# PSUM placement and cross-engine ordering of the stabiliser columns and scores in the mLSTM head, first head and later heads

A Trainium2 kernel in raw Bass, reviewed for correctness before it was run.

## The reference

~~~python
import math
import jax, jax.numpy as jnp
from jax import lax
import numpy as np
D_MODEL = 2048
BATCH = 1
SEQ = 256
DEPTH = 2
DEC_BATCH = 8
DEC_SEQ = 8
PAST_LEN = 2048
PAGE_SIZE = 128
N_META = 16
EPS = 1e-6
MLSTM_HEADS = 4
MLSTM_DV = D_MODEL // MLSTM_HEADS
MLSTM_DK = MLSTM_DV // 2
MLSTM_CHUNK = 64
QK_WIDTH = MLSTM_HEADS * MLSTM_DK
V_WIDTH = MLSTM_HEADS * MLSTM_DV
MLSTM_IN_WIDTH = 2 * QK_WIDTH + 2 * V_WIDTH + 2 * MLSTM_HEADS
POOL_WINDOWS = (2, 4, 8, 16)
POOL_GROUPS = len(POOL_WINDOWS)
POOL_GROUP_DIM = D_MODEL // POOL_GROUPS
POOL_PAD = max(POOL_WINDOWS) - 1
D_FF = (8 * D_MODEL // 3 + 127) // 128 * 128
CONV_WIDTH = 3
CONV_PAD = CONV_WIDTH - 1
N_MLSTM_LAYERS = (DEPTH + 1) // 2
N_POOL_LAYERS = DEPTH // 2
kernel_name = 'mlstm_pool_hybrid_decode_step'
def rms_norm(x, g):
    xf = x.astype(jnp.float32)
    y = xf * lax.rsqrt(jnp.mean(xf * xf, axis=-1, keepdims=True) + EPS)
    return (y * g.astype(jnp.float32)).astype(x.dtype)
def mlstm_chunk(carry, inp):
    C, n, m = carry
    q, k, v, ig, lf = inp
    L = q.shape[2]
    b = jnp.cumsum(lf, axis=-1)
    causal = jnp.tril(jnp.ones((L, L), dtype=bool))
    d = jnp.where(causal, b[..., :, None] - b[..., None, :] + ig[..., None, :], -jnp.inf)
    inter = b + m[..., None]
    m_t = jnp.maximum(inter, jnp.max(d, axis=-1))
    w_inter = jnp.exp(inter - m_t)
    s = jnp.einsum('bhtk,bhsk->bhts', q, k) * jnp.exp(d - m_t[..., None])
    num = w_inter[..., None] * jnp.einsum('bhtk,bhkv->bhtv', q, C) + jnp.einsum('bhts,bhsv->bhtv', s, v)
    den = w_inter * jnp.einsum('bhtk,bhk->bht', q, n) + jnp.sum(s, axis=-1)
    h = num / jnp.maximum(jnp.abs(den), jnp.exp(-m_t))[..., None]
    m_new = m_t[..., -1]
    decay_prev = jnp.exp(b[..., -1] + m - m_new)
    w_k = jnp.exp(b[..., -1:] - b + ig - m_new[..., None])
    wk = w_k[..., None] * k
    C_new = decay_prev[..., None, None] * C + jnp.einsum('bhsk,bhsv->bhkv', wk, v)
    n_new = decay_prev[..., None] * n + jnp.sum(wk, axis=2)
    return (C_new, n_new, m_new), h
def mlstm_scan(q, k, v, ig, lf, state):
    B, H, S, _ = q.shape
    L = math.gcd(S, MLSTM_CHUNK)
    nc = S // L
    def split(a):
        a = a.reshape(a.shape[:2] + (nc, L) + a.shape[3:])
        return jnp.moveaxis(a, 2, 0)
    state, h = lax.scan(mlstm_chunk, state, (split(q), split(k), split(v), split(ig), split(lf)))
    h = jnp.moveaxis(h, 0, 2).reshape(B, H, S, MLSTM_DV)
    return h, state
def mlstm_mixer(u, w_in, b_gate, g_out, w_out, state, lead):
    B, S, _ = u.shape
    f32 = jnp.float32
    proj = u @ w_in
    q, k, v, o, gates = jnp.split(proj, [QK_WIDTH, 2 * QK_WIDTH, 2 * QK_WIDTH + V_WIDTH, 2 * QK_WIDTH + 2 * V_WIDTH], axis=-1)
    def heads(a, dh):
        return a.reshape(B, S, MLSTM_HEADS, dh).transpose(0, 2, 1, 3).astype(f32)
    q = heads(q, MLSTM_DK) * (MLSTM_DK ** -0.5)
    k = heads(k, MLSTM_DK)
    v = heads(v, MLSTM_DV)
    gates = (gates.astype(f32) + b_gate.astype(f32)).transpose(0, 2, 1)
    ig = gates[:, :MLSTM_HEADS]
    lf = jax.nn.log_sigmoid(gates[:, MLSTM_HEADS:])
    state = tuple(s.astype(f32) for s in state)
    if lead > 0:
        h0, state = mlstm_scan(q[:, :, :lead], k[:, :, :lead], v[:, :, :lead], ig[:, :, :lead], lf[:, :, :lead], state)
        h1, state = mlstm_scan(q[:, :, lead:], k[:, :, lead:], v[:, :, lead:], ig[:, :, lead:], lf[:, :, lead:], state)
        h = jnp.concatenate([h0, h1], axis=2)
    else:
        h, state = mlstm_scan(q, k, v, ig, lf, state)
    h = h * lax.rsqrt(jnp.mean(h * h, axis=-1, keepdims=True) + EPS)
    h = h.transpose(0, 2, 1, 3).reshape(B, S, V_WIDTH) * g_out.astype(f32)
    h = h * jax.nn.sigmoid(o.astype(f32))
    return h.astype(u.dtype) @ w_out, state
def pool_mixer(u, buf, pos0, w_pool, scale):
    B, S, D = u.shape
    f32 = jnp.float32
    ext = jnp.concatenate([buf.astype(f32), u.astype(f32)], axis=1)
    cs = jnp.concatenate([jnp.zeros((B, 1, D), f32), jnp.cumsum(ext, axis=1)], axis=1)
    end = cs[:, POOL_PAD + 1:]
    pos = pos0 + jnp.arange(S)
    groups = []
    for gi, w in enumerate(POOL_WINDOWS):
        sl = slice(gi * POOL_GROUP_DIM, (gi + 1) * POOL_GROUP_DIM)
        start = cs[:, POOL_PAD + 1 - w:POOL_PAD + 1 - w + S, sl]
        cnt = jnp.minimum(w, pos + 1).astype(f32)[None, :, None]
        groups.append((end[..., sl] - start) / cnt)
    pooled = jnp.concatenate(groups, axis=-1) - ext[:, POOL_PAD:]
    y = jnp.einsum('bsgc,gcd->bsgd', pooled.reshape(B, S, POOL_GROUPS, POOL_GROUP_DIM), w_pool.astype(f32))
    y = y.reshape(B, S, D) * scale.astype(f32)
    return y.astype(u.dtype), ext[:, -POOL_PAD:].astype(u.dtype)
def conv_ffn(u, buf, w_up, conv_w, conv_b, w_down):
    S = u.shape[1]
    g, a = jnp.split(u @ w_up, 2, axis=-1)
    ext = jnp.concatenate([buf.astype(g.dtype), g], axis=1)
    gc = conv_b + sum(conv_w[j] * ext[:, j:j + S] for j in range(CONV_WIDTH))
    h = jax.nn.silu(gc) * a
    return h @ w_down, ext[:, -CONV_PAD:]
def trunk(x, st_C, st_n, st_m, st_pool, st_conv, lead, pos0, norm_mix, norm_ffn, norm_final,
          w_mlstm_in, b_mlstm_gate, g_mlstm_out, w_mlstm_out, w_pool, pool_scale, w_up, conv_w, conv_b, w_down):
    new_C, new_n, new_m, new_pool, new_conv = [], [], [], [], []
    for layer in range(DEPTH):
        j = layer // 2
        u = rms_norm(x, norm_mix[layer])
        if layer % 2 == 0:
            y, (C, n, m) = mlstm_mixer(u, w_mlstm_in[j], b_mlstm_gate[j], g_mlstm_out[j], w_mlstm_out[j],
                                       (st_C[j], st_n[j], st_m[j]), lead)
            new_C.append(C)
            new_n.append(n)
            new_m.append(m)
        else:
            y, pbuf = pool_mixer(u, st_pool[j], pos0, w_pool[j], pool_scale[j])
            new_pool.append(pbuf)
        x = x + y.astype(x.dtype)
        u = rms_norm(x, norm_ffn[layer])
        y, cbuf = conv_ffn(u, st_conv[layer], w_up[layer], conv_w[layer], conv_b[layer], w_down[layer])
        new_conv.append(cbuf)
        x = x + y.astype(x.dtype)
    out = rms_norm(x, norm_final)
    return (out, jnp.stack(new_C), jnp.stack(new_n), jnp.stack(new_m), jnp.stack(new_pool), jnp.stack(new_conv))
def setup_inputs(seed: int = 0) -> dict:
    key = jax.random.key(seed)
    ks = jax.random.split(key, 24)
    nrm = jax.random.normal
    H = MLSTM_HEADS
    x_prompt = nrm(ks[0], (BATCH, SEQ, D_MODEL), jnp.float32)
    x_sample = nrm(ks[1], (DEC_BATCH, DEC_SEQ, D_MODEL), jnp.float32)
    state_mlstm_C = 0.5 * nrm(ks[2], (N_MLSTM_LAYERS, DEC_BATCH, H, MLSTM_DK, MLSTM_DV), jnp.float32)
    state_mlstm_n = nrm(ks[3], (N_MLSTM_LAYERS, DEC_BATCH, H, MLSTM_DK), jnp.float32)
    state_mlstm_m = nrm(ks[4], (N_MLSTM_LAYERS, DEC_BATCH, H), jnp.float32)
    state_pool = nrm(ks[5], (N_POOL_LAYERS, DEC_BATCH, POOL_PAD, D_MODEL), jnp.float32)
    state_ffn_conv = nrm(ks[6], (DEPTH, DEC_BATCH, CONV_PAD, D_FF), jnp.float32)
    meta_tokens = nrm(ks[7], (N_META, D_MODEL), jnp.float32)
    norm_mix = 1.0 + 0.02 * nrm(ks[8], (DEPTH, D_MODEL), jnp.float32)
    norm_ffn = 1.0 + 0.02 * nrm(ks[9], (DEPTH, D_MODEL), jnp.float32)
    norm_final = 1.0 + 0.02 * nrm(ks[10], (D_MODEL,), jnp.float32)
    w_mlstm_in = nrm(ks[11], (N_MLSTM_LAYERS, D_MODEL, MLSTM_IN_WIDTH), jnp.float32) * D_MODEL ** -0.5
    f_bias = jnp.linspace(3.0, 6.0, H, dtype=jnp.float32)
    b_mlstm_gate = jnp.concatenate([0.1 * nrm(ks[12], (N_MLSTM_LAYERS, H), jnp.float32),
                                    f_bias + 0.1 * nrm(ks[13], (N_MLSTM_LAYERS, H), jnp.float32)], axis=-1)
    g_mlstm_out = 1.0 + 0.02 * nrm(ks[14], (N_MLSTM_LAYERS, V_WIDTH), jnp.float32)
    w_mlstm_out = nrm(ks[15], (N_MLSTM_LAYERS, V_WIDTH, D_MODEL), jnp.float32) * V_WIDTH ** -0.5
    w_pool = nrm(ks[16], (N_POOL_LAYERS, POOL_GROUPS, POOL_GROUP_DIM, POOL_GROUP_DIM), jnp.float32) * POOL_GROUP_DIM ** -0.5
    pool_scale = 1.0 + 0.02 * nrm(ks[17], (N_POOL_LAYERS, D_MODEL), jnp.float32)
    w_up = nrm(ks[18], (DEPTH, D_MODEL, 2 * D_FF), jnp.float32) * D_MODEL ** -0.5
    conv_w = nrm(ks[19], (DEPTH, CONV_WIDTH, D_FF), jnp.float32) * CONV_WIDTH ** -0.5
    conv_b = 0.01 * nrm(ks[20], (DEPTH, D_FF), jnp.float32)
    w_down = nrm(ks[21], (DEPTH, D_FF, D_MODEL), jnp.float32) * D_FF ** -0.5
    return {'x_prompt': x_prompt, 'x_sample': x_sample,
            'state_mlstm_C': state_mlstm_C, 'state_mlstm_n': state_mlstm_n, 'state_mlstm_m': state_mlstm_m,
            'state_pool': state_pool, 'state_ffn_conv': state_ffn_conv,
            'meta_tokens': meta_tokens, 'norm_mix': norm_mix, 'norm_ffn': norm_ffn, 'norm_final': norm_final,
            'w_mlstm_in': w_mlstm_in, 'b_mlstm_gate': b_mlstm_gate, 'g_mlstm_out': g_mlstm_out,
            'w_mlstm_out': w_mlstm_out, 'w_pool': w_pool, 'pool_scale': pool_scale,
            'w_up': w_up, 'conv_w': conv_w, 'conv_b': conv_b, 'w_down': w_down}
def reference(x_prompt, x_sample, state_mlstm_C, state_mlstm_n, state_mlstm_m, state_pool, state_ffn_conv,
              meta_tokens, norm_mix, norm_ffn, norm_final, w_mlstm_in, b_mlstm_gate, g_mlstm_out, w_mlstm_out,
              w_pool, pool_scale, w_up, conv_w, conv_b, w_down):
    f32 = jnp.float32
    B = x_prompt.shape[0]
    H = MLSTM_HEADS
    weights = (norm_mix, norm_ffn, norm_final, w_mlstm_in, b_mlstm_gate, g_mlstm_out, w_mlstm_out,
               w_pool, pool_scale, w_up, conv_w, conv_b, w_down)
    meta = jnp.broadcast_to(meta_tokens.astype(x_prompt.dtype)[None], (B, N_META, D_MODEL))
    xp = jnp.concatenate([meta, x_prompt], axis=1)
    zC = jnp.zeros((N_MLSTM_LAYERS, B, H, MLSTM_DK, MLSTM_DV), f32)
    zn = jnp.zeros((N_MLSTM_LAYERS, B, H, MLSTM_DK), f32)
    zm = jnp.zeros((N_MLSTM_LAYERS, B, H), f32)
    zpool = jnp.zeros((N_POOL_LAYERS, B, POOL_PAD, D_MODEL), x_prompt.dtype)
    zconv = jnp.zeros((DEPTH, B, CONV_PAD, D_FF), x_prompt.dtype)
    yp, C_p, n_p, m_p, pool_p, conv_p = trunk(xp, zC, zn, zm, zpool, zconv, N_META, 0, *weights)
    y_prompt = yp[:, N_META:]
    y_sample, C_s, n_s, m_s, pool_s, conv_s = trunk(x_sample, state_mlstm_C, state_mlstm_n, state_mlstm_m,
                                                     state_pool, state_ffn_conv, 0, PAST_LEN, *weights)
    return (y_prompt, y_sample, C_p, n_p, m_p, pool_p, conv_p, C_s, n_s, m_s, pool_s, conv_s)
_drawn_inputs = setup_inputs
def setup_inputs(seed=0):
    import zlib
    import numpy as np
    out = dict(_drawn_inputs(seed))
    spreads = {}
    factors = {'norm_final': 8.175,
     'g_mlstm_out': 14.148,
     'pool_scale': 16.116,
     'conv_b': 23.887,
     'norm_ffn': 2.742}
    for name, (base, spread) in spreads.items():
        noise = np.random.default_rng([zlib.crc32(name.encode()), seed]).standard_normal(out[name].shape)
        drawn = base * np.exp(spread * noise) if base else spread * noise
        out[name] = __import__('jax').numpy.asarray(drawn.astype(out[name].dtype))
    for name, factor in factors.items():
        out[name] = (out[name] * factor).astype(out[name].dtype)
    return out
~~~

## The kernel before

This version failed with a data race:

~~~text
PsumBankConflict: PSUM bank conflict (core 0): PE WRITE(bank1) and the earlier DVE READ(bank1) both use PSUM bank 1, partitions 0-31, and nothing orders them: the earlier instruction is DVE instruction #73 and engine PE is only synchronized with DVE instructions through #71. Two engines may not access one 2048-byte PSUM bank within the same 32-partition quadrant at the same time, reads included and whether or not their bytes overlap (here partitions 0-127 on DVE and 0-127 on PE): the bank is one single-ported RAM per partition and the hardware does not arbitrate. On trn2 the NEFF runs to completion and NRT reports TRAINIUM_NC_ERROR_TYPE_PSUM_COLLISION (NRT_EXEC_COMPLETED_WITH_ERR, code 1004), a colliding read can return corrupted data and a colliding Activation or DVE write is mostly dropped; measured for every pairing of a PE write, an Activation read or write and a DVE read or write in one block, clean across quadrants and across banks. Order the two with a semaphore wait, or put them on different banks. (neuron-cc's scheduler fences such pairs, in a pass concourse does not run; Tile serializes the accesses to each PSUM bank.)
Prior Instruction I-14265 : DVE TensorCopy wait:S[gcol_mm]>=1 out=[dt.float32@gcol_set:[[24, 128], [1, 24]]] in=[dt.float32@bank1_set+384:[[512, 128], [1, 24]]]  update:S[gcol_a]++1
[cut]
~~~

Parts that the change does not touch are left out, as marked.

~~~python
from contextlib import ExitStack
import concourse.bass as bass
from concourse import mybir
F32 = mybir.dt.float32
F32R = mybir.dt.float32r
ALU = mybir.AluOpType
ACT = mybir.ActivationFunctionType
P = 128
D = 2048
KT = D // P
META, SEQ = 16, 256
NP = META + SEQ
NB, NS = 8, 8
T = NP + NB * NS
H, DK, DV = 4, 256, 512
QK_W = H * DK
V_W = H * DV
EPS = 1e-6
F = 5504
FT = F // P
TOK = [(0, 128), (128, 128), (256, T - 256)]
TL = TOK[2][1]
PADW = 15
CW = 512
SLOTS = 4
TA = 3 * 128
STRIPS, PER = 4, 2
X0, X1, X2, XW = 0, NP, NP + NP - 128, NP + NP - 128 + 128
SPANS = [(0, P), (P - PADW, P), (2 * P - 2 * PADW, T - 2 * P + 2 * PADW)]
OUTS = [(META - 2, P), (P, 2 * P - PADW), (2 * P - PADW, T)]
WINDOWS = (2, 4, 8, 16)
GW = 2 + NP + NB * (2 + NS)
BIG = -1.0e38
PIECES = (slice(0, D // 4), slice(D // 4, D // 2), slice(D // 2, D))
C_HEAD = 3 * (KT // 2) + 4 * 2
C_FFN0 = H * C_HEAD
PASS_T = 8
N_PASS = FT // PASS_T
C_PASS = 4 * (KT // 2) + 4 * (PASS_T // 2)
TAIL_T = FT - N_PASS * PASS_T
C_TAIL = 2 * (KT // 2) + 4 * 2
C_POOL = C_FFN0 + N_PASS * C_PASS + C_TAIL
C_FFN1 = C_POOL + 4 * 2
HB = 2 * N_PASS + 1
C_END = C_FFN1 + N_PASS * C_PASS + C_TAIL
E_HEAD = 12 + 16
E_FFN0 = H * E_HEAD
E_PASS = 16 + 16
E_TAIL = 2 * TAIL_T + 16
E_POOL = E_FFN0 + N_PASS * E_PASS + E_TAIL
E_FFN1 = E_POOL + 16
E_END = E_FFN1 + N_PASS * E_PASS + E_TAIL
# ... lines 53 to 69 left out
def program(nc, I, O):
    with ExitStack() as ctx:
        def sb(name, shape, dt=F32):
            return ctx.enter_context(nc.sbuf_tensor(name, shape, dt))
        def sem(name):
            return ctx.enter_context(nc.semaphore(name))
        bank = [ctx.enter_context(nc.psum_tensor(f"bank{i}", [P, 512], F32)) for i in range(8)]
        SA, SB = bank[0:4], bank[4:8]
        YB = [SA[2], SA[3], SA[0], SA[1]] + SB
# ... lines 79 to 87 left out
        ones = sb("ones", [P, P])
        mask = sb("mask", [P, XW])
        par = sb("par", [P, 7 * KT])
        cpar = sb("cpar", [P, 2, 4, FT])
# ... lines 92 to 101 left out
        negeye = sb("negeye", [H, H])
        gcol = sb("gcol", [P, 3, 2, H])
        hcol = sb("hcol", [P, 3, 2])
        mb = sb("mb", [P, NB, H])
# ... lines 106 to 114 left out
        AREA = 16550
        area = sb("area", [P, AREA])
        def view(at, n, parts=P):
            assert at + n <= AREA
            return area[0:parts, at:at + n]
        at = 0
        qk = view(0, 4 * TA).rearrange("p (f t) -> p f t", t=TA)
        v = view(1536, 4 * TA).rearrange("p (f t) -> p f t", t=TA)
        hn = view(1536, 3 * DV).rearrange("p (s n) -> p s n", n=DV)
        hf = view(1536, 4 * T).rearrange("p (f t) -> p f t", t=T)
# ... lines 125 to 127 left out
        X = view(5184, XW)
        PS0 = view(5728, TA)
        PS1 = view(6112, 256)
        PS2 = view(6368, P)
        wkp = view(5728, 3 * DK).rearrange("p (s n) -> p s n", n=DK)
        wsum = view(6496, 6)
# ... lines 134 to 136 left out
        WI = view(8550, NB * NS)
        qm = view(14758, 2 * NB * 32).rearrange("p (k b n) -> p k b n", k=2, n=32)
        qn = view(15270, 2 * P).rearrange("p (k n) -> p k n", k=2)
        Cr = [view(at, 2 * DV).rearrange("p (k n) -> p k n", k=2)
              for at in [0] + [8614 + i * 2 * DV for i in range(6)] + [15526]]
        def owned(ap, n=32):
            return ap.rearrange("p (s c) -> p s c", c=n)[:, :, n - 16:]
# ... lines 144 to 154 left out
        E = view(0, 4 * GW).rearrange("p (f t) -> p f t", t=GW)
# ... lines 156 to 162 left out
        XT = [view(at, D, n) for at, (_, n) in zip((0, 3392, 5440), SPANS)]
        diag = view(7668, D).rearrange("p (k n) -> p k n", n=P)
        psto = view(7668, D, SPANS[2][1])
        band, mixer, at = [], [], 9716
        for (c0, c1), (_, n) in zip(OUTS, SPANS):
            for tables in (band, mixer):
                tables.append(view(at, 4 * (c1 - c0), n).rearrange("p (w n) -> p w n", w=4))
                at += 4 * (c1 - c0)
        past = view(at, 4 * (OUTS[2][1] - OUTS[2][0]), NB * PADW).rearrange("p (w n) -> p w n", w=4)
        pbuf = view(13000, D, NB * PADW)
        ytok = view(7668, 3 * D).rearrange("p (s n) -> p s n", n=D)
# ... lines 174 to 193 left out
        row_abs, row_exp, row_ln, rows_ready = sem("row_abs"), sem("row_exp"), sem("row_ln"), sem("rows_ready")
        gcol_mm, gcol_a, gcol_em = sem("gcol_mm"), sem("gcol_a"), sem("gcol_em")
        mrow_ready, mb_ready, mb_read = sem("mrow_ready"), sem("mb_ready"), sem("mb_read")
        x_exp, pm_ready, qm_ready = sem("x_exp"), sem("pm_ready"), sem("qm_ready")
        s_ready, kt_ready, ps_ready, ktok_ready = sem("s_ready"), sem("kt_ready"), sem("ps_ready"), sem("ktok_ready")
        sig_done, vt_ready, vtok_a, vtok_v = sem("sig_done"), sem("vt_ready"), sem("vtok_a"), sem("vtok_v")
        num_ready, den_ready, den_read = sem("num_ready"), sem("den_ready"), sem("den_read")
# ... lines 201 to 368 left out
        def _(pe):
            def split_products(out, kt, s, j, m, xhk, xlk, first, last):
# ... lines 371 to 373 left out
                return pe.matmul(out, wl, xhk, start=False, stop=last)
            def gemm(banks, c, k0, nkt, nt, xhi, xlo, c0, free=None, guard=None, fresh=None, amid=None):
                for i in range((nkt + 1) // 2):
                    if amid and i in amid:
                        amid[i]()
                    s = (k0 + i) % SLOTS
                    pe.wait_ge(lo_done, c + (k0 + i + 1))
# ... lines 381 to 421 left out
                m_.then_inc(gates_mm, 1)
            def row_scales():
                pe.wait_ge(rdiag_ready, 1)
                for s, (t0, n) in enumerate(TOK):
                    m_ = pe.matmul(SB[0][:, t0:t0 + n], ones[0:n, :], rdiag[0:n, s, 0:n], start=True, stop=True)
                m_.then_inc(rbc_mm, 1)
                pe.wait_ge(gates_read, 1)
                pe.matmul(SB[1][0:36, 0:T], pick[:, :], gsum, start=True, stop=True).then_inc(gates_sum, 1)
            def parameters():
                pe.wait_ge(in_tab, 16 * 7)
                for i in range(2):
                    for s in range(2):
                        at = (2 * i + s) * 2 * FT
                        m_ = pe.transpose(SB[2][:, at:at + 2 * FT], ctok[:, 2 * i + s, :], ident[0:2 * FT, 0:2 * FT])
                m_.then_inc(st_tr, 1)
                for k in range(2):
                    m_ = pe.transpose(SB[3][:, k * 32:(k + 1) * 32], ntok[:, k * P:(k + 1) * P], ident[0:32, 0:32])
                m_.then_inc(st_tr, 1)
            pe.wait_ge(consts, 1)
            pe.wait_ge(in_par, 16 * 5)
            pe.transpose(SB[3][:, 0:7 * KT], ptok, ident[0:7 * KT, 0:7 * KT]).then_inc(st_tr, 1)
            to_features(0)
            def sum_squares(out, k):
                pe.wait_ge(ssq_ready, k)
                pe.matmul(out, ones[:, :], sums[k], start=True, stop=True).then_inc(rms_mm, 1)
            def new_states(h, e):
                def products(r):
                    i, k = r // 2, r % 2
                    if r == 0:
                        pe.wait_ge(evac, e)
                        pe.wait_ge(wkb_ready, h + 1)
                    else:
                        pe.wait_ge(c_updated, 16 * h + 4 * r)
                    for s in range(STRIPS):
                        own = slice(32 * s, 32 * s + 32)
                        pe.matmul(SB[s][:, :], wkb[own, i, k * P:(k + 1) * P], vtok[own, 2, :],
                                  start=True, stop=True).then_inc(cnew_ready, 1)
                return {at: (lambda r=r: products(r)) for r, at in enumerate((1, 2, 4, 5))}
            def head(h, c, e):
                first = isinstance(h, int)
                def columns():
                    pe.wait_ge(rows_ready, 1)
                    pe.wait_ge(evac, e + 4)
                    for s in range(3):
                        cols = slice(s * P, s * P + P) if s < 2 else slice(0, P)
                        at = TA + s * 8
                        pe.transpose(SA[1][:, at:at + 4], row[8][0:H, cols] if s < 2 else rpad[0], ident[0:H, 0:H])
                        m_ = pe.transpose(SA[1][:, at + 4:at + 8], mtrow[:, cols] if s < 2 else rpad[1], ident[0:H, 0:H])
                    m_.then_inc(gcol_mm, 1)
                    stabilisers(SA[3])
                def stabilisers(out):
                    pe.wait_ge(mrow_ready, h + 1)
                    pe.matmul(out[:, 0:T], ones[32:32 + H, :], mm[:, :], start=True, stop=True).then_inc(mb_ready, 1)
                def next_stabilisers():
                    pe.wait_ge(c_updated, 16 * h)
                    stabilisers(SB[3])
                if first:
                    gemm(SA, c, 0, KT, 4, xh, xl, 0, fresh=lambda kt: pe.wait_ge(xl_done, kt + 2),
                         amid={1: lambda: to_features(1), 2: lambda: to_features(2), 3: lambda: to_features(3), 4: gates,
                               5: row_scales, 6: parameters})
                    guard = {0: (r_ready, 1), 1: (rows_ready, 1), 2: (st_ev, 10), 3: (st_ev, 11)}
                else:
                    gemm(SA, c, 0, KT, 4, xh, xl, 0, free=after(e - 8), amid={**new_states(h - 1, e), 7: next_stabilisers})
                    guard = {t: (c_updated, 16 * h) for t in range(3)}
                    guard[3] = (mb_read, h + 1)
                def scores():
                    pe.wait_ge(evac, e + 4)
                    for s, (out, t0, t1) in enumerate(((SA[0][:, X0:X1], 0, NP), (SA[0][:, X1:X2], P, NP),
                                                       (SA[2][:, TA:TA + P], 2 * P, TA))):
                        for k in range(2):
                            m_ = pe.matmul(out, qk[:, 2 + k, s * P:(s + 1) * P], qk[:, k, t0:t1],
                                           start=(k == 0), stop=(k == 1))
                    m_.then_inc(s_ready, 1)
                    for k in range(2):
                        for s in range(3):
                            m_ = pe.transpose(SA[1 + k][:, s * P:(s + 1) * P], qk[:, 2 + k, s * P:(s + 1) * P], ident[:, :])
                    m_.then_inc(kt_ready, 1)
                def values():
                    pe.wait_ge(evac, e + 8)
                    for f in range(4):
                        for s in range(3):
                            m_ = pe.transpose(SB[f][:, s * P:(s + 1) * P], v[:, f, s * P:(s + 1) * P], ident[:, :])
                        m_.then_inc(vt_ready, 1)
                def own_numerators():
                    pe.wait_ge(vtok_v, h + 1)
                    pe.wait_ge(vtok_a, h + 1)
                    pe.wait_ge(qm_ready, h + 1)
                    one = ones[:, 0:1]
                    pe.matmul(SB[3][:, 0:1], PS0[:, 0:P], one, start=True, stop=True)
                    pe.matmul(SB[3][:, 1:2], PS0[:, P:2 * P], one, start=True, stop=False)
                    pe.matmul(SB[3][:, 1:2], PS1[:, 0:P], one, start=False, stop=True)
                    pe.matmul(SB[3][:, 2:3], PS0[:, 2 * P:TA], one, start=True, stop=False)
                    pe.matmul(SB[3][:, 2:3], PS1[:, P:2 * P], one, start=False, stop=False)
                    pe.matmul(SB[3][:, 2:3], qn[:, 0, :], one, start=False, stop=False)
                    pe.matmul(SB[3][:, 2:3], qn[:, 1, :], one, start=False, stop=False)
                    pe.matmul(SB[3][:, 2:3], PS2, one, start=False, stop=True).then_inc(den_ready, 1)
                    pe.matmul(SB[0][:, :], PS0[:, 0:P], vtok[:, 0, :], start=True, stop=True).then_inc(num_ready, 1)
                    pe.matmul(SB[1][:, :], PS0[:, P:2 * P], vtok[:, 0, :], start=True, stop=False)
                    pe.matmul(SB[1][:, :], PS1[:, 0:P], vtok[:, 1, :], start=False, stop=True).then_inc(num_ready, 1)
                    pe.matmul(SB[2][:, :], PS0[:, 2 * P:TA], vtok[:, 0, :], start=True, stop=False)
                    pe.matmul(SB[2][:, :], PS1[:, P:2 * P], vtok[:, 1, :], start=False, stop=False)
                def past_numerators():
                    for b in range(NB):
                        pe.wait_ge(c_landed[b], 16 * (h + 1))
                    for i in range(PER):
                        for k in range(2):
                            for s in range(STRIPS):
                                b = PER * s + i
                                pe.matmul(SB[2][32 * s:32 * s + 32, :], qm[:, k, b, :], Cr[b][:, k, :],
                                          start=False, stop=False, skip_group_check=True)
                    pe.matmul(SB[2][:, :], PS2, vtok[:, 2, :], start=False, stop=True).then_inc(num_ready, 1)
                    pe.wait_ge(den_read, h + 1)
                    for k in range(2):
                        out = SB[3][:, 16 * k:16 * k + 3 * STRIPS]
                        ends = X[:, X2:XW].rearrange("p (s c) -> p s c", c=32)[:, :, META - 1:32:NS]
                        pe.matmul(out, ktok[:, 2, k * P:(k + 1) * P], ends, start=True, stop=False)
                        pe.matmul(out[:, 0:1], ktok[:, 0, k * P:(k + 1) * P], X[:, X1 - 1:X1], start=False, stop=False)
                        m_ = pe.matmul(out[:, 0:1], ktok[:, 1, k * P:(k + 1) * P], X[:, X2 - 1:X2], start=False, stop=True)
                    m_.then_inc(n_ready, 1)
                def hidden():
                    pe.wait_ge(n_read, h + 1)
                    pe.wait_ge(hn_ready, 3 * h + 3)
                    for s, (t0, n) in enumerate(((0, P), (P, P), (2 * P, P))):
                        for f in range(4):
                            m_ = pe.transpose(SB[f][:, t0:t0 + n], hn[:, s, f * P:(f + 1) * P], ident[:, :])
                    m_.then_inc(ht_ready, 1)
                gemm(SB, c, 8, KT, 4, xh, xl, 0, free=None if first else after(e - 4), guard=guard,
                     amid={1: columns, 2: scores} if first else {2: scores})
                gemm(SA, c, 16, KT, 4, xh, xl, 0,
                     guard={0: (ps_ready, h + 1), 1: (ktok_ready, h + 1)},
                     amid={1: values, 3: own_numerators, 4: past_numerators, 7: hidden})
                for k in range(2):
                    pe.wait_ge(wkp_ready, h + 1)
                    pe.wait_ge(evac, e + (8 + (1, 4)[k]))
                    for s in range(3):
                        m_ = pe.matmul(SA[2 + k][:, :], wkp[:, s, k * P:(k + 1) * P], vtok[:, s, :],
                                       start=(s == 0), stop=(s == 2))
                    m_.then_inc(cp_ready, 1)
                guard = {2: (cst_ready, 2 * h + 1), 3: (cst_ready, 2 * h + 2)}
                for n in range(4):
                    gemm((SA, SB)[n % 2], c, 24 + 2 * n, 4, 4, hh, hl, 0,
                         free=after(e + 4 + 4 * n) if n >= 2 else None, guard=guard if n == 0 else None,
                         fresh=(lambda kt: pe.wait_ge(hl_ready, 4 * h + (kt + 2))) if n == 0 else None)
            def ffn(i, c, e, j, nq, nt, amid_last=None):
                first = isinstance(j, int) and j == 0
                fresh = (lambda kt: pe.wait_ge(xl_done, (1 + i) * KT + kt + 2)) if first else None
                n_q = nq * nt
                eb = 0
                k0 = 0
                for q in range(nq):
                    hj = i * HB + 2 * j + q
                    def history():
                        pe.wait_ge(evac, e + eb)
                        if first and q == 0 and i == 0:
                            pe.wait_ge(c_updated, 16 * H)
                        wait_apart(pe, pe_passed, hb_landed[q], 16 * (j + 1 + (i * (N_PASS + 1 - q))))
                        for t in range(nt):
                            m_ = pe.transpose(SB[2][:, t * 2 * NB:(t + 1) * 2 * NB], hb[:, q, t * P:(t + 1) * P],
                                              ident[0:2 * NB, 0:2 * NB])
                        m_.then_inc(hist_mm, 1)
                    amid = {4: history}
                    if first and q == 0 and i == 0:
                        amid = {**new_states(H - 1, e), 7: history}
                    gemm(SA, c, k0, KT, nt, xh, xl, G0[i],
                         free=after(e + (eb - 8)), fresh=fresh if q == 0 else None,
                         guard={2: (tail_read, hj)} if q == 1 else None, amid=amid)
                    k0 += KT // 2
                    if first and q == 0:
                        pe.wait_ge(evac, e)
                        sum_squares(SB[3][:, 0:T], (1, 3)[i])
                    guard = {2: (hist_read, hj + 1)}
                    if first and q == 0:
                        guard[3] = (rt_ready, (2, 4)[i])
                    gemm(SB, c, k0, KT, nt, xh, xl, A0[i], free=after(e + (eb - 4)), guard=guard,
                         amid={4: lambda: tails(q, nt, hj + 1)})
                    k0 += KT // 2
                    eb += 2 * nt
                hj = i * HB + 2 * j + nq
                for n in range(4):
# ... lines 601 to 606 left out
                    gemm((SA, SB)[n % 2], c, k0, n_q, 4, hh, hl, A0[i], free=free, guard={2: (tail_read, hj)} if n == 0 else None,
                         fresh=(lambda kt: pe.wait_ge(hl_ready, 4 * H + i * FT + 8 * j + min(kt + 2, n_q))) if n == 0 else None,
                         amid={1: amid_last} if n == 3 and amid_last else None)
                    k0 += (n_q + 1) // 2
            def tails(q, nt, n):
# ... lines 612 to 712 left out
        def _(act):
# ... lines 714 to 764 left out
            def row_squares(p):
                act.wait_ge(in_x[p], 16 * 5)
                cols = PIECES[p]
                for s, (t0, n) in enumerate(TOK):
                    if p + s:
                        act.wait_ge(row_sq, 3 * p + s)
                    nc.scalar.activation(spent[0:n, 0:cols.stop - cols.start], xtok[0:n, s, cols], ACT.Square,
                                         accum_out=parts[0:n, s, p:p + 1]).then_inc(row_sq, 1)
            at = 0
            for a in (I["norm_mix"], I["norm_ffn"], I["norm_final"].rearrange("(a n) -> a n", a=1), I["g_mlstm_out"],
                      I["pool_scale"]):
                n = a.shape[0] * KT
                act.dma_start(ptok[at:at + n, :], a.rearrange("a (k p) -> (a k) p", p=P)).then_inc(in_par, 16)
                at += n
            hi(0, 0)
            gather(0)
# ... lines 781 to 813 left out
            def head(h, c, e):
# ... lines 815 to 820 left out
                else:
                    his(c, 10, 12)
                    act.wait_ge(gcol_a, 1)
                    nc.scalar.activation(gcol[:, :, 1], gcol[:, :, 1], ACT.Exp, scale=-1.0).then_inc(gcol_em, 1)
                act.wait_ge(mb_read, h + 1)
                nc.scalar.activation(X, X, ACT.Exp)
                nc.scalar.activation(WI, WI, ACT.Exp).then_inc(x_exp, 1)
                his(c, 12 if first else 11, 14)
                act.wait_ge(kt_ready, h + 1)
                for k in range(2):
                    m_ = nc.scalar.activation(ktok[:, :, k * P:(k + 1) * P],
                                              SA[1 + k][:, 0:TA].rearrange("p (s n) -> p s n", n=P), ACT.Copy)
                m_.then_inc(ktok_ready, 1)
                his(c, 14, 20)
                if not first:
                    act.wait_ge(cst_stored, 16 * h)
                for f in range(2):
                    act.wait_ge(vt_ready, 4 * h + f + 1)
                    m_ = nc.scalar.activation(vtok[:, :, f * P:(f + 1) * P],
                                              SB[f][:, 0:TA].rearrange("p (s n) -> p s n", n=P), ACT.Copy)
                m_.then_inc(vtok_a, 1)
                sqrt_table()
# ... lines 843 to 987 left out
        def _(dve):
            step = Chain(dve, dve_step)
            V = nc.vector
# ... lines 991 to 1055 left out
            V.scalar_tensor_tensor(row[4][h4], row[2][h4], -1.0, row[2][h4], ALU.mult, ALU.min).then_inc(row_abs, 1)
            lo(0, 8)
            dve.wait_ge(row_ln, 1)
            step(V.scalar_tensor_tensor(row[3][h4], row[2][h4], 0.0, row[6][h4], ALU.min, ALU.subtract))
            step(V.tensor_tensor_scan(row[7][h4], row[9][h4], row[3][h4], 0.0, ALU.mult, ALU.add))
            step(V.tensor_tensor(row[8][h4], row[1][h4], row[7][h4], ALU.subtract))
            step(V.tensor_copy(row[4][h4], row[8][h4]))
            V.tensor_scalar(row[4][h4, 0:1], row[8][h4, 0:1], 0.0, None, ALU.max)
            step(V.tensor_tensor(row[4][h4, NP:T:NS], row[8][h4, NP:T:NS], row[11][h4, 0:NB], ALU.max))
            step(V.tensor_tensor_scan(mrow[:, :], row[10][h4], row[4][h4], 0.0, ALU.add, ALU.max))
            step(V.tensor_tensor(mtrow[:, :], row[7][h4], mrow[:, :], ALU.add))
            for to, src in ((rpad[0], row[8][h4]), (rpad[1], mtrow[:, :])):
                V.tensor_copy(to[:, 0:META], src[:, 2 * P:NP])
                m_ = V.tensor_copy(owned(to), owned(src[:, NP:], 16))
            m_.then_inc(rows_ready, 1)
            dve.wait_ge(st_tr, 14)
            V.tensor_copy(cpar[:, :].rearrange("p i a f -> p (i a f)"), SB[2][:, 0:8 * FT]).then_inc(st_ev, 1)
            dve.wait_ge(st_tr, 15)
            V.tensor_copy(nT[:, :, :, :].rearrange("p k b h -> p (k b h)"), SB[3][:, 0:64]).then_inc(st_ev, 1)
            def head(h, c, e):
                first = isinstance(h, int) and h == 0
                if not first:
                    dve.wait_ge(mb_ready, h)
                V.tensor_scalar(mm[:, :], mrow[:, :], negeye[:, bass.ds(h, 1)], None, ALU.mult).then_inc(mrow_ready, 1)
                if not first:
                    update(h - 1, c, 0)
                    scales(h, SB[3])
                los(c, 9, 11)
                if first:
                    dve.wait_ge(cleared, 1)
                else:
                    dve.wait_ge(c_stored[0], 16 * h)
                dve.wait_ge(chunk_used, c + 8)
                for t in range(4):
                    if t < 2:
                        V.scalar_tensor_tensor(qk[:, t, 0:NP], SA[t][:, 0:NP], DK ** -0.5, rbc[:, 0:NP], ALU.mult, ALU.mult)
                        V.scalar_tensor_tensor(owned(qk[:, t, 2 * P:]), owned(SA[t][:, NP:T], 16), DK ** -0.5,
                                               owned(rbc[:, NP:], 16), ALU.mult, ALU.mult).then_inc(evac, 1)
                    else:
                        V.tensor_tensor(qk[:, t, 0:NP], SA[t][:, 0:NP], rbc[:, 0:NP], ALU.mult)
                        V.tensor_tensor(owned(qk[:, t, 2 * P:]), owned(SA[t][:, NP:T], 16), owned(rbc[:, NP:], 16),
                                        ALU.mult).then_inc(evac, 1)
                lo(c, 11)
                if first:
                    dve.wait_ge(gcol_mm, 1)
                    V.tensor_copy(gcol[:, :].rearrange("p s a h -> p (s a h)"), SA[1][:, TA:TA + 24]).then_inc(gcol_a, 1)
                    lo(c, 12)
                    dve.wait_ge(gcol_em, 1)
                    scales(h, SA[3])
                dve.wait_ge(x_exp, h + 1)
                V.tensor_tensor(X, X, mask[:, :], ALU.mult).then_inc(pm_ready, 1)
                dve.wait_ge(evac, e + 2)
                def of(ap, i):
                    return ap[:, :, :].rearrange("p k (s c) -> p k s c", c=32)[:, :, :, META + NS * i:META + NS * i + NS]
                def qmi(i):
                    return qm[:, :, i::PER, META + NS * i:META + NS * i + NS]
                for i in range(PER):
                    w = WI.rearrange("p (s c) -> p s c", c=PER * NS)[:, :, NS * i:NS * i + NS]
                    step.mark(V.tensor_tensor(qmi(i), of(qk[:, 0:2, 2 * P:], i),
                                              w.unsqueeze(1).to_broadcast([P, 2, STRIPS, NS]), ALU.mult))
                step.sync()
                for i in range(PER):
                    m_ = V.tensor_tensor(of(qn, i), qmi(i),
                                         nh[:, :, i::PER].unsqueeze(3).to_broadcast([P, 2, STRIPS, NS]), ALU.mult)
                m_.then_inc(qm_ready, 1)
                los(c, 13 if first else 12, 14)
                dve.wait_ge(s_ready, h + 1)
                dve.wait_ge(pm_ready, h + 1)
                if not first:
                    dve.wait_ge(ps_clear, h)
                V.tensor_tensor(PS0[:, 0:NP], SA[0][:, X0:X1], X[:, X0:X1], ALU.mult)
                V.tensor_tensor(PS1[:, 0:NP - P], SA[0][:, X1:X2], X[:, X1:X2], ALU.mult)
                V.tensor_tensor(PS2, SA[2][:, TA:TA + P], X[:, X2:XW], ALU.mult).then_inc(ps_ready, 1)
                los(c, 14, 19)
                dve.wait_ge(chunk_used, c + 16)
                for t in range(4):
                    V.tensor_tensor(v[:, t, 0:NP], SB[t][:, 0:NP], rbc[:, 0:NP], ALU.mult)
                    V.tensor_tensor(owned(v[:, t, 2 * P:]), owned(SB[t][:, NP:T], 16), owned(rbc[:, NP:], 16),
                                    ALU.mult).then_inc(evac, 1)
                lo(c, 19)
                if not first:
                    dve.wait_ge(cst_stored, 16 * h)
                for f in range(2, 4):
                    dve.wait_ge(vt_ready, 4 * h + f + 1)
                    m_ = V.tensor_copy(vtok[:, :, f * P:(f + 1) * P], SB[f][:, 0:TA].rearrange("p (s n) -> p s n", n=P))
                m_.then_inc(vtok_v, 1)
                los(c, 20, 23)
                dve.wait_ge(den_ready, h + 1)
                V.tensor_copy(stat[:, 0], SB[3][:, 0:3]).then_inc(den_read, 1)
                dve.wait_ge(den_read, h + 1)
                step(V.scalar_tensor_tensor(stat[:, 1], stat[:, 0], -1.0, stat[:, 0], ALU.mult, ALU.max))
                step(V.tensor_tensor(stat[:, 1], stat[:, 1], hcol[:, :, 1], ALU.max))
                step(V.reciprocal(stat[:, 2], stat[:, 1]))
                step(V.tensor_tensor(stat[:, 1], stat[:, 2], stat[:, 2], ALU.mult))
                lo(c, 23)
                dve.wait_ge(n_ready, h + 1)
                for k in range(2):
                    step.mark(V.tensor_tensor(nt2[:, k], nh[:, k], WI[:, NS - 1::NS], ALU.mult))
                step.sync()
                for k in range(2):
                    ends = SB[3][:, 16 * k:16 * k + 3 * STRIPS].rearrange("p (s c) -> p s c", c=3)
                    V.tensor_tensor(nT[:, k, :, bass.ds(h, 1)].rearrange("p (s i) a -> p s (i a)", i=PER),
                                    nt2[:, k].rearrange("p (s i) -> p s i", i=PER), ends[:, :, 1:3], ALU.add)
                    m_ = V.tensor_copy(nP[:, k, bass.ds(h, 1)], SB[3][:, 16 * k:16 * k + 1])
                m_.then_inc(n_read, 1)
                dve.wait_ge(ss_done, 3 * h + 3)
                V.tensor_tensor(stat[:, 4], stat[:, 1], stat[:, 3], ALU.mult).then_inc(z_ready, 1)
                dve.wait_ge(z_sqrt, h + 1)
                step(V.reciprocal(stat[:, 6], stat[:, 5]))
                step(V.tensor_tensor(stat[:, 7], stat[:, 6], stat[:, 2], ALU.mult))
                for s in range(3):
                    V.tensor_scalar(hn[:, s], SB[s][:, :], stat[:, 7, s:s + 1], None, ALU.mult).then_inc(hn_ready, 1)
                los(c, 24, 27)
                dve.wait_ge(chunk_used, c + 24)
                for f in (2, 0, 1, 3):
                    V.tensor_tensor(o[:, f], SA[f][:, 0:T], rbc[:, :], ALU.mult).then_inc(evac, 1)
                def low(f):
                    dve.wait_ge(hh_ready, 4 * h + f + 1)
                    V.tensor_tensor(hl[:, f], hf[:, f], hh[:, f].bitcast(F32), ALU.subtract).then_inc(hl_ready, 1)
                dve.wait_ge(ht_ready, h + 1)
                for f in range(4):
                    dve.wait_ge(sig_done, 4 * h + (2, 3, 3, 4)[f])
                    V.scalar_tensor_tensor(hf[:, f, 0:NP], SB[f][:, 0:NP], gh[:, f:f + 1], o[:, f, 0:NP], ALU.mult, ALU.mult)
                    V.scalar_tensor_tensor(owned(hf[:, f, NP:], 16), owned(SB[f][:, 2 * P:TA]), gh[:, f:f + 1],
                                           owned(o[:, f, NP:], 16), ALU.mult, ALU.mult).then_inc(hf_ready, 1)
                    if f:
# ... lines 1182 to 1190 left out
            def scales(h, nM):
                V.tensor_copy(hcol[:, :, :].unsqueeze(3), gcol[:, :, :, bass.ds(h, 1)])
                V.tensor_copy(mbh[:, :].unsqueeze(2), mb[:, :, bass.ds(h, 1)])
                V.tensor_copy(nh[:, :, :].unsqueeze(3), nT[:, :, :, bass.ds(h, 1)])
                step(V.tensor_copy(gh[:, :], par[:, bass.ds(5 * KT + 4 * h, 4)]))
                dve.wait_ge(mb_ready, h + 1)
                V.tensor_scalar(X[:, X0:X1], nM[:, 0:NP], hcol[:, 0, 0:1], 0.0, ALU.add, ALU.min)
                V.tensor_scalar(X[:, X1:X2], nM[:, P:NP], hcol[:, 1, 0:1], 0.0, ALU.add, ALU.min)
                V.tensor_scalar(X[:, X2:X2 + META], nM[:, 2 * P:NP], hcol[:, 2, 0:1], 0.0, ALU.add, ALU.min)
                V.tensor_scalar(owned(X[:, X2:XW]), owned(nM[:, NP:T], 16), hcol[:, 2, 0:1], 0.0, ALU.add, ALU.min)
                V.tensor_tensor(seqs(WI), seqs(nM[:, NP:T]), mbh[:, :].unsqueeze(2).to_broadcast([P, NB, NS]),
                                ALU.add).then_inc(mb_read, 1)
            def update(h, c, k0):
                for r in range(4):
# ... lines 1205 to 1338 left out
        def _(pool):
            step = Chain(pool, pool_step)
            G = nc.gpsimd
# ... lines 1342 to 1346 left out
            G.memset(stat[:, :, :], 1.0)
            G.memset(gcol[:, :, :, :], 0.0)
            G.memset(parts[:, :, :], 1.0)
            G.memset(pick[:, :], 0.0)
# ... lines 1351 to 1364 left out
            step(G.memset(mask[:, :], 1.0))
            for x0, x1 in ((X0, X1), (X1, X2)):
                G.affine_select(out=mask[:, x0:x1], in_=mask[:, x0:x1], compare_op=ALU.is_ge, fill=0.0, base=0,
                                pattern=[[1, x1 - x0]], channel_multiplier=-1)
            step(G.affine_select(out=mask[:, X2:XW], in_=mask[:, X2:XW], compare_op=ALU.is_ge, fill=0.0, base=0,
                                 pattern=[[1, P]], channel_multiplier=-1))
            for s in range(STRIPS):
                at = X2 + 32 * s
                own = mask[:, at + META:at + 32].rearrange("p (b s) -> p b s", s=NS)
                G.affine_select(out=own, in_=own, compare_op=ALU.is_ge, fill=0.0, base=-META - 32 * s,
                                pattern=[[-NS, PER], [0, NS]], channel_multiplier=1)
                if s:
                    G.memset(mask[:, at:at + META], 0.0)
            G.memset(area[0:H, 7528:7784], 0.0)
            G.memset(area[:, 14758:15526], 0.0).then_inc(consts, 1)
            pool.wait_ge(st_tr, 14)
            pool.wait_ge(row_sq, 9)
            G.memset(area[:, 5184:6496], 0.0)
            holes = area[:, 0:8 * TA].rearrange("p (f t) -> p f t", t=TA)[:, :, 2 * P + 32:TA]
            G.memset(holes.rearrange("p f (s c) -> p f s c", c=32)[:, :, :, 0:META], 0.0).then_inc(cleared, 1)
            def sum_of_squares(k):
# ... lines 1386 to 1397 left out
            def head(h):
# ... lines 1399 to 1403 left out
                pool.wait_ge(qm_ready, h + 1)
                ends = X[:, X2:XW].rearrange("p (s c) -> p s c", c=32)[:, :, META + NS - 1:32:NS]
                part = wsum[:, 0:4].rearrange("p (s i) -> p s i", i=PER)
                G.tensor_tensor(part, ends[:, 0:2], ends[:, 2:4], ALU.add).then_inc(wsum_ready, 1)
# ... lines 1408 to 1414 left out
                G.tensor_scalar(wkp[:, 0], ktok[:, 0], X[:, X1 - 1:X1], None, ALU.mult)
                G.tensor_scalar(wkp[:, 1], ktok[:, 1], X[:, X2 - 1:X2], None, ALU.mult)
                G.tensor_scalar(wkp[:, 2], ktok[:, 2], X[:, X2 + META - 1:X2 + META], None, ALU.mult).then_inc(wkp_ready, 1)
                wait_apart(pool, pool_passed, cp_ready, 2 * h + 2)
                G.memset(PS0[:, NP:TA], 0.0)
                G.memset(PS1[:, NP - P:], 0.0).then_inc(ps_clear, 1)
            head(0)
# ... lines 1422 to 1506 left out
INPUTS = ["x_prompt", "x_sample", "state_mlstm_C", "state_mlstm_n", "state_mlstm_m", "state_pool", "state_ffn_conv",
          "meta_tokens", "norm_mix", "norm_ffn", "norm_final", "w_mlstm_in", "b_mlstm_gate", "g_mlstm_out",
          "w_mlstm_out", "w_pool", "pool_scale", "w_up", "conv_w", "conv_b", "w_down"]
OUTPUTS = [("y_prompt", (1, SEQ, D)), ("y_sample", (NB, NS, D)), ("C_prompt", (1, 1, H, DK, DV)), ("n_prompt", (1, 1, H, DK)),
# ... lines 1511 to 1513 left out
def kernel(**inputs):
# ... lines 1515 to 1519 left out
    for name in INPUTS:
        a = np.ascontiguousarray(inputs[name])
        arrays[f"in_{name}"] = a
        I[name] = nc.dram_tensor(f"in_{name}", a.shape, mybir.dt.from_np(a.dtype), kind="ExternalInput").ap()
    for name, shape in OUTPUTS:
        O[name] = nc.dram_tensor(f"out_{name}", shape, F32, kind="ExternalOutput").ap()
# ... lines 1526 to 1529 left out
~~~

## The change

The change keeps PE from writing a PSUM bank while another engine still reads it. In the first head, `scores` now waits for `gcol_a` and `mb_read`. That covers both DVE's copy of the gate columns out of SA[1] and its reads of the stabiliser broadcast in SA[3]. The call moves from chunk 2 to chunk 4 of the SB product so that PE has weight work meanwhile. The third score block moves from SA[2] to SA[3] in every head, so DVE's score reads no longer share a bank with the key transposes that PE writes and ACT reads.

~~~diff
--- before.py
+++ after.py
@@ -463,9 +463,9 @@
                     pe.wait_ge(rows_ready, 1)
                     pe.wait_ge(evac, e + 4)
                     for s in range(3):
                         cols = slice(s * P, s * P + P) if s < 2 else slice(0, P)
-                        at = TA + s * 8
+                        at = s * 8
                         pe.transpose(SA[1][:, at:at + 4], row[8][0:H, cols] if s < 2 else rpad[0], ident[0:H, 0:H])
                         m_ = pe.transpose(SA[1][:, at + 4:at + 8], mtrow[:, cols] if s < 2 else rpad[1], ident[0:H, 0:H])
                     m_.then_inc(gcol_mm, 1)
                     stabilisers(SA[3])
@@ -484,11 +484,14 @@
                     gemm(SA, c, 0, KT, 4, xh, xl, 0, free=after(e - 8), amid={**new_states(h - 1, e), 7: next_stabilisers})
                     guard = {t: (c_updated, 16 * h) for t in range(3)}
                     guard[3] = (mb_read, h + 1)
                 def scores():
+                    if first:
+                        pe.wait_ge(gcol_a, 1)
+                        pe.wait_ge(mb_read, 1)
                     pe.wait_ge(evac, e + 4)
                     for s, (out, t0, t1) in enumerate(((SA[0][:, X0:X1], 0, NP), (SA[0][:, X1:X2], P, NP),
-                                                       (SA[2][:, TA:TA + P], 2 * P, TA))):
+                                                       (SA[3][:, 0:P], 2 * P, TA))):
                         for k in range(2):
                             m_ = pe.matmul(out, qk[:, 2 + k, s * P:(s + 1) * P], qk[:, k, t0:t1],
                                            start=(k == 0), stop=(k == 1))
                     m_.then_inc(s_ready, 1)
@@ -545,9 +548,9 @@
                         for f in range(4):
                             m_ = pe.transpose(SB[f][:, t0:t0 + n], hn[:, s, f * P:(f + 1) * P], ident[:, :])
                     m_.then_inc(ht_ready, 1)
                 gemm(SB, c, 8, KT, 4, xh, xl, 0, free=None if first else after(e - 4), guard=guard,
-                     amid={1: columns, 2: scores} if first else {2: scores})
+                     amid={1: columns, 4: scores} if first else {2: scores})
                 gemm(SA, c, 16, KT, 4, xh, xl, 0,
                      guard={0: (ps_ready, h + 1), 1: (ktok_ready, h + 1)},
                      amid={1: values, 3: own_numerators, 4: past_numerators, 7: hidden})
                 for k in range(2):
@@ -1097,9 +1100,9 @@
                                         ALU.mult).then_inc(evac, 1)
                 lo(c, 11)
                 if first:
                     dve.wait_ge(gcol_mm, 1)
-                    V.tensor_copy(gcol[:, :].rearrange("p s a h -> p (s a h)"), SA[1][:, TA:TA + 24]).then_inc(gcol_a, 1)
+                    V.tensor_copy(gcol[:, :].rearrange("p s a h -> p (s a h)"), SA[1][:, 0:24]).then_inc(gcol_a, 1)
                     lo(c, 12)
                     dve.wait_ge(gcol_em, 1)
                     scales(h, SA[3])
                 dve.wait_ge(x_exp, h + 1)
@@ -1124,9 +1127,9 @@
                 if not first:
                     dve.wait_ge(ps_clear, h)
                 V.tensor_tensor(PS0[:, 0:NP], SA[0][:, X0:X1], X[:, X0:X1], ALU.mult)
                 V.tensor_tensor(PS1[:, 0:NP - P], SA[0][:, X1:X2], X[:, X1:X2], ALU.mult)
-                V.tensor_tensor(PS2, SA[2][:, TA:TA + P], X[:, X2:XW], ALU.mult).then_inc(ps_ready, 1)
+                V.tensor_tensor(PS2, SA[3][:, 0:P], X[:, X2:XW], ALU.mult).then_inc(ps_ready, 1)
                 los(c, 14, 19)
                 dve.wait_ge(chunk_used, c + 16)
                 for t in range(4):
                     V.tensor_tensor(v[:, t, 0:NP], SB[t][:, 0:NP], rbc[:, 0:NP], ALU.mult)
~~~

## The check

The check is the build for the chip, then a run in the instruction-level simulator with its race detector on. The run must end, and the outputs must be finite and agree with the reference within bounds. The ways it can end:

A. it passes
B. a data race: two accesses to the same memory (SBUF, PSUM or DRAM) that nothing orders, a PSUM bank conflict among them
C. a semaphore race: a wait that different increments can meet, or an increment or clear that is not ordered with a wait and can change what the wait sees
D. deadlock or hang: instructions wait on each other for ever, whether the build finds the cycle, the simulator stops, or the run times out
E. NaN or inf turns up in an output or on the way
F. wrong values: finite, but they differ from the reference by more than the check allows
G. a read of memory that was never written or still holds another tile's data, or an access out of bounds
H. the build refuses the kernel: no space, an operand or instruction that the hardware rules do not allow, or a check of the builder such as low-precision accumulation
I. the chip stops the program with an error

## The review, before the run

**Reported conflict, SA[1].** PE writes the columns to `SA[1][:, 0:24]`, and DVE copies them after `gcol_mm`. The key transposes overwrite SA[1] only in `scores`, now behind `pe.wait_ge(gcol_a, 1)`. Writer and reader use the same 24 columns (3 × 8), matching `gcol` [P,3,2,H]. Closed.

**SA[3], first head.** `stabilisers(SA[3])` writes 336 columns and DVE's `scales` reads them. The last of those reads carries `mb_read`. PE waits for `mb_read` 1 before writing `SA[3][:, 0:P]`. Safe.

**SA[3], later heads.** The stabilisers are in SB[3] there. SA[3] is free after `evac, e + 4`.

**Score readers.** After `s_ready`, DVE reads SA[0] and SA[3], while PE transposes into SA[1] and SA[2] and ACT reads those two. No bank is shared. The old PS2 operand in SA[2] did share one.

**Reuse by the gemm at chunk 16.** Its guards are `ps_ready` for bank 0 and `ktok_ready` for bank 1. SA[3] comes after both if banks are visited in order. Safe.

**Shapes.** X2 is 416, so both SA[0] score blocks fit in 512 columns. Each block closes its accumulation group before the next one starts.

**Weight slots, SLOTS = 4.** Chunk 12 needs chunk 8 used, and PE uses chunk 8 before `columns`. Chunk 13 needs chunk 9, also used before `scores` at step 4. Chunks 9 to 11 have their `lo` issued before or beside the gcol copy. Moving `scores` to step 4 starves no slot.

**Engine order in the first head (least trust).** PE now waits for `mb_read`, so its producers must be followed.

DVE runs in this order:
- `los(c, 9, 11)`, the evacuations, then `lo(c, 11)`
- wait `gcol_mm`, then the copy with `gcol_a`
- **`lo(c, 12)`**
- wait `gcol_em`
- `scales`, which gives `mb_read`

ACT runs in this order:
- `his(c, 10, 12)`, which is chunks 10 and 11
- wait `gcol_a`, then the Exp with `gcol_em`
- **`act.wait_ge(mb_read, h + 1)`**
- the X and WI exponentials
- `his(c, 12 if first else 11, 14)`, which is chunks 12 and 13

The ranges are half-open on both engines. ACT goes 10–12, 12–14, 14–20; DVE goes 9–11, 11, 12, 13–14, 14–19.

The low part of a chunk needs its high part. The visible analogue `low(f)` waits `hh_ready` and subtracts the rounded high half. PE's chunk wait is on `lo_done`, which fits low following high.

So DVE at `lo(c, 12)` waits for high part 12. ACT makes that only after `mb_read`, and DVE signals `mb_read` only after `lo(c, 12)`. This is a two-engine cycle, and no PE progress breaks it. PE then stops in `scores` at `mb_read`.

Later heads do not have this cycle. There `scales` runs before `los(c, 9, 11)`, so `mb_read` is already out when DVE asks for chunk 11.

The earlier failure does not clear the path. The old `scores` ran at step 2 without waiting for the gcol copy, so the detector could stop the run before DVE's block mattered. The named DVE read, #73, sits just before `lo(c, 12)`. The change edits neither ACT's range nor the place of `lo(c, 12)`.

The bodies of `hi` and `lo` are left out. If some other engine makes high part 12, the cycle disappears and the change looks sound. ACT's contiguous ranges argue against that.

**Semaphore counts.** `gcol_a`, `gcol_em` and `gcol_mm` rise once, for the first head. `mb_read` rises once per head. No ambiguous wait was found.

**Numerics and uninitialised reads.** The arithmetic is unchanged, and every relocated read covers columns just written.

Chances: A 0.19, B 0.09, C 0.02, D 0.64, E 0.01, F 0.02, G 0.01, H 0.01, I 0.01.

Forecast: D.

## The result

The version deadlocked.

~~~text
DeadlockException: Deadlock detected!
simulate(): machine quiescent with 12 timeline(s) still parked — deadlock:
  core 0 I-11702: parked on SemWait { wait: SyncWait { sync_type: semaphore, id: 148, ant_name: Some("mb_read"), wait_mode: sem_ge_imm, wait_value: Some(1), wait_reg: None }, receive_overhead_ns: 8 }
  core 0 I-11703: parked on DeviceAcquire { device: Engine { engine: Activation, component: WAIT_STAGE }, role: OTHER, parts: DeviceParts { mask: 65535, mode: 0 } }
  core 0 I-11705: parked on DeviceAcquire { device: Engine { engine: Activation, component: WAIT_STAGE }, role: OTHER, parts: DeviceParts { mask: 65535, mode: 0 } }
  core 0 I-132: parked on SemWait { wait: SyncWait { sync_type: semaphore, id: 105, ant_name: Some("lo_done"), wait_mode: sem_ge_imm, wait_value: Some(13), wait_reg: None }, receive_overhead_ns: 0 }
  core 0 I-14269: parked on SemWait { wait: SyncWait { sync_type: semaphore, id: 104, ant_name: Some("hi_done"), wait_mode: sem_ge_imm, wait_value: Some(13), wait_reg: None }, receive_overhead_ns: 7 }
  core 0 I-14271: parked on DeviceAcquire { device: Engine { engine: DVE, component: WAIT_STAGE }, role: OTHER, parts: DeviceParts { mask: 65535, mode: 0 } }
  core 0 I-14272: parked on DeviceAcquire { device: Engine { engine: DVE, component: WAIT_STAGE }, role: OTHER, parts: DeviceParts { mask: 65535, mode: 0 } }
  core 0 I-14273: parked on DeviceAcquire { device: Engine { engine: DVE, component: WAIT_STAGE }, role: OTHER, parts: DeviceParts { mask: 65535, mode: 0 } }
  core 0 I-14274: parked on DeviceAcquire { device: Engine { engine: DVE, component: WAIT_STAGE }, role: OTHER, parts: DeviceParts { mask: 65535, mode: 0 } }
  core 0 I-14276: parked on DeviceAcquire { device: Engine { engine: DVE, component: WAIT_STAGE }, role: OTHER, parts: DeviceParts { mask: 65535, mode: 0 } }
  core 0 I-16765: parked on SemWait { wait: SyncWait { sync_type: semaphore, id: 150, ant_name: Some("pm_ready"), wait_mode: sem_ge_imm, wait_value: Some(1), wait_reg: None }, receive_overhead_ns: 8 }
  core 0 I-2961: parked on SemWait { wait: SyncWait { sync_type: semaphore, id: 148, ant_name: Some("mb_read"), wait_mode: sem_ge_imm, wait_value: Some(1), wait_reg: None }, receive_overhead_ns: 12 }
  Core 0: DVE waits for ACT, ACT waits for DVE.
  The program has branches, so an instruction said to be still to come may never run.
[cut]
~~~

## The repair

A later version passed the same check. Against the failing version:

~~~diff
--- before.py
+++ after.py
@@ -819,22 +819,23 @@
                 if not first:
                     his(c, 4, 9)
                     c_stores(h - 1, 0)
                     his(c, 9, 11)
                     c_stores(h - 1, 1)
                 else:
                     his(c, 10, 12)
                     act.wait_ge(gcol_a, 1)
                     nc.scalar.activation(gcol[:, :, 1], gcol[:, :, 1], ACT.Exp, scale=-1.0).then_inc(gcol_em, 1)
+                    hi(c, 12)
                 act.wait_ge(mb_read, h + 1)
                 nc.scalar.activation(X, X, ACT.Exp)
                 nc.scalar.activation(WI, WI, ACT.Exp).then_inc(x_exp, 1)
-                his(c, 12 if first else 11, 14)
+                his(c, 13 if first else 11, 14)
                 act.wait_ge(kt_ready, h + 1)
                 for k in range(2):
                     m_ = nc.scalar.activation(ktok[:, :, k * P:(k + 1) * P],
                                               SA[1 + k][:, 0:TA].rearrange("p (s n) -> p s n", n=P), ACT.Copy)
                 m_.then_inc(ktok_ready, 1)
                 his(c, 14, 20)
                 if not first:
                     act.wait_ge(cst_stored, 16 * h)
                 for f in range(2):
~~~

## Which parts matter

Each of these was run through the same check:

- only the part of the repair at lines 828 to 828 (from `act.wait_ge(mb_read, h + 1)`) of the failing version: failed with a data race ("RaceCondition: Single-core race (core 0) / READ(w_raw) without proper synchronization with prior op WRITE(w_raw) that updates raw_landed0 to 144, but this READ only waited on raw_landed0 >= 128. The prior op is SDMA packets on HWDGE queue of SP (qSPDynamicHW) engines 0,1,2,3,4,5,6,7,8,9,10,11,12,13,14,15 (#66 on engine 0). / Prior Instruction I-132 :  SP DMACopy wait:S[lo_done]>=13 out=[dt.float32@w_raw_set:[[4096, 128], [1, 512]]] in=[dt.float32@in_w_mlstm_in_set+4096:[[6152, 128], [1, 512]]] queue=qSPDynamicHW mode=Copy oob_is_err=True cce_op=AluOpType")
- only the part of the repair at lines 831 to 831 (from `his(c, 12 if first else 11, 14)`) of the failing version: deadlocked, as before

## Why

The fault is a two-engine cycle between DVE and ACT in the first head. It lies in code that the change did not edit. For that head `c` is 0, so a wait for 13 means chunk 12 is done. PE's `pe.wait_ge(lo_done, c + (k0 + i + 1))` shows this counting, and the tool prints the same 13 for `hi_done`.

DVE's code order:
- `lo(c, 11)`
- `dve.wait_ge(gcol_mm, 1)`, then the copy that raises `gcol_a`
- `lo(c, 12)`
- `dve.wait_ge(gcol_em, 1)`
- `scales(h, SA[3])`, whose last instruction raises `mb_read`

ACT's code order:
- `his(c, 10, 12)`, which covers chunks 10 and 11
- `act.wait_ge(gcol_a, 1)`, then the Exp that raises `gcol_em`
- `act.wait_ge(mb_read, h + 1)`
- the Exps of X and WI, which raise `x_exp`
- `his(c, 12 if first else 11, 14)`, the first place where ACT makes high part 12

DVE stops in `lo(c, 12)`. The tool shows I-14269 parked on `hi_done`, wait value 13, with later instructions parked waiting to acquire DVE's wait stage. ACT's `hi` of chunk 12 would release it, but that comes after the `mb_read` wait. I-11702 is parked there with wait value 1, and later instructions are parked waiting to acquire ACT's wait stage. `mb_read` comes from `scales`, which follows `lo(c, 12)` on DVE. The tool's summary says the same: "DVE waits for ACT, ACT waits for DVE."

The other parked waits are downstream. I-132, waiting for `lo_done` 13, is an SP copy; the partial run prints its source as `w_mlstm_in` at offset 4096. That is the first output-gate column (2 × 1024 + 2048) and fits the load of chunk 16. I-2961, on `mb_read` 1, fits the new wait in PE's `scores`. I-16765, on `pm_ready` 1, needs DVE's mask multiply, which comes later. The tool does not print the engine of these last two.

The repair adds `hi(c, 12)` before the `mb_read` wait and starts the later range at 13 for the first head. High part 12 then depends on neither `mb_read` nor anything behind it. DVE can finish `lo(c, 12)`, run `scales` and release ACT. This removes the cycle rather than hiding it, and the repaired version passes.

The part runs show that both lines are needed:
- **Range edit alone.** It still deadlocks. Nothing makes high part 12 before the wait.
- **Early `hi(c, 12)` alone.** It ends in a data race on `w_raw`. With the range still starting at 12, chunk 12 is converted twice. The early conversion lets `lo_done` reach 13, and SP then refills the slot. The repeated `hi` waits only for `raw_landed0 >= 128`, while the refill raises it to 144. The numbers fit chunk 12 as the fourth chunk in slot 0 (0, 4, 8, 12) with two transfers of 16 per chunk. The message does not name the reader, and the body of `hi` is left out, so this reading is inferred.

The moved PSUM columns, the move of the third score block to SA[3] and the new waits in `scores` stay unchanged in the passing version. They are not the cause. PE's `mb_read` wait is a victim, since the cycle closes without PE.

The code order of DVE and ACT was the same before the change. That version stopped at its bank conflict, so whether it would have deadlocked here is not run. Moving DVE's `lo(c, 12)` below `scales` would also break this cycle by code order (not run).

## On a chip

Yes: the same waits would leave the chip hung until the runtime's timeout. This rests on the code and on the Trainium skill's "Debugging Trainium Hangs", which lists unsatisfiable semaphore waits as a cause of hangs; its PSUM page says ScalarE and VectorE queues are strict FIFO, so neither engine can run its later releasing instruction early. No run on a chip is shown.

## The review in hindsight

The review forecast the right letter and named the cycle that the tool reported. The deciding step was to write out DVE's and ACT's orders side by side and read the chunk ranges as half-open. That put `his(c, 10, 12)` short of chunk 12 and the next range behind `mb_read`, while DVE's `lo(c, 12)` stood before `scales`.

It also said rightly that the earlier race could have ended the run before this block mattered, that PE would stop in `scores` as a third waiter, and that later heads are free of the cycle because `scales` comes before `los(c, 9, 11)` there.

It inferred that the low part needs the high part from `low(f)` and PE's `lo_done` wait, and marked the left-out bodies as the remaining doubt. The tool's `hi_done` wait of 13 settles that. No real flaw shows in the decisive step.

## What to carry to other kernels

When a race report stops a kernel early, trace the engines past that point before trusting the fix: a deadlock can lie in unedited lines just behind it. For two engines that feed each other through several semaphores, list each one's waits and signals in code order, with half-open ranges expanded to chunk numbers, and check that no signal sits behind a wait that needs it. When an item is pulled forward out of a range, shrink the range in the same edit. Here, pulling it forward alone gave a data race on a refilled buffer, and shrinking the range alone left the deadlock.
